# A change to a kernel

A Trainium2 kernel in raw Bass. Each change is traced through the code before it is run; then its result is given, and at the end why.

## The inputs

From the reference program:

~~~python
D_MODEL = 1024
BATCH = 1
SEQ = 256
DEPTH = 2
DEC_BATCH = 8
DEC_SEQ = 4
PAST_LEN = 2048
PAGE_SIZE = 128
D_MIX = D_MODEL
D_A = D_MIX // 4
D_B = D_MIX // 4
D_C = D_MIX // 4
D_D = D_MIX - D_A - D_B - D_C
CONV_A_W = 31
CONV_C_W = 3
CHUNK = 128
N_HEADS_B = 4
HD_B = D_B // N_HEADS_B
POOL_WINDOWS = (2, 4, 8, 16)
N_POOL_GROUPS = 4
POOL_GC = D_D // N_POOL_GROUPS
POOL_PAST = 15
D_IN = 2 * D_A + 2 * D_B + 3 * D_C + D_D
SPLIT_POINTS = (D_A, 2 * D_A, 2 * D_A + D_B, 2 * D_A + 2 * D_B, 2 * D_A + 2 * D_B + D_C,
                2 * D_A + 2 * D_B + 2 * D_C, 2 * D_A + 2 * D_B + 3 * D_C)
D_FF = (7 * D_MODEL) // 2
N_EXPERTS = 8
TOP_K = 2
MOE_BLOCK = 128
N_DENSE = (DEPTH + 1) // 2
N_MOE = DEPTH // 2
ALPHA = (2.0 * DEPTH) ** 0.25
BETA = (8.0 * DEPTH) ** -0.25
LN_EPS = 1e-5
kernel_name = "hymba_conv_gmlp_pool_deepnorm_decode"
~~~

The reference program's inputs, by name, type and shape:

~~~text
x_prompt: float32 [1, 256, 1024]
x_sample: float32 [8, 4, 1024]
state_conv_a: float32 [2, 8, 30, 256]
state_conv_c: float32 [2, 8, 2, 256]
state_pool_d: float32 [2, 8, 15, 256]
ln_in_g: float32 [1024]
ln_in_b: float32 [1024]
w_in: float32 [2, 1024, 2048]
conv_a_w: float32 [2, 31, 256]
conv_a_b: float32 [2, 256]
ln_a_g: float32 [2, 256]
ln_a_b: float32 [2, 256]
ln_v_g: float32 [2, 256]
ln_v_b: float32 [2, 256]
w_s: float32 [2, 4, 128, 128]
b_s: float32 [2, 4, 128]
conv_c_w: float32 [2, 3, 256]
w_pool: float32 [2, 4, 64, 64]
pool_scale: float32 [2, 256]
w_out: float32 [2, 1024, 1024]
ln_mix_g: float32 [2, 1024]
ln_mix_b: float32 [2, 1024]
w_ff_gate: float32 [1, 1024, 3584]
w_ff_up: float32 [1, 1024, 3584]
w_ff_down: float32 [1, 3584, 1024]
w_router: float32 [1, 1024, 8]
w_e_gate: float32 [1, 8, 1024, 3584]
w_e_up: float32 [1, 8, 1024, 3584]
w_e_down: float32 [1, 8, 3584, 1024]
ln_ffn_g: float32 [2, 1024]
ln_ffn_b: float32 [2, 1024]
~~~

## The kernel

This version passes the check below. Parts that the changes do not touch are left out, as marked.

~~~python
from contextlib import ExitStack
import numpy as np
import concourse.bass as bass
from concourse import mybir
ALU = mybir.AluOpType
ACT = mybir.ActivationFunctionType
AX_X = mybir.AxisListType.X
F32 = mybir.dt.float32
F32R = mybir.dt.float32r
I32 = mybir.dt.int32
U32 = mybir.dt.uint32
P = 128
DEPTH, D_MODEL, SEQ, DEC_BATCH, DEC_SEQ = 2, 1024, 256, 8, 4
N_SAMPLE = DEC_BATCH * DEC_SEQ
TOKENS = SEQ + N_SAMPLE
KB = D_MODEL // P
# ... lines 17 to 26 left out
TT = 3
TC = TOKENS + 2
XW = 304
TILE_ROWS = [P, P, TOKENS - 2 * P]
SLOTS = 6
SPLIT = 3
FPC = 2
CH = KB * FPC * P
GROUPS = FB // FPC
# ... lines 36 to 41 left out
W = 128
# ... lines 43 to 84 left out
def build(nc, t_in, t_out):
    ctx = ExitStack()
    with ctx:
# ... lines 88 to 134 left out
        rstd_tok = sb("rstd_tok", [P, TT])
# ... lines 136 to 141 left out
        bank = [ctx.enter_context(nc.psum_tensor(f"bank{i}", [P, 512], F32)) for i in range(8)]
# ... lines 143 to 196 left out
        h_tok_hi = over_work("h_tok_hi", [P, TT, D_MODEL])
        h_tok_lo = over_work("h_tok_lo", [P, TT, D_MODEL])
        sel = over_work("sel", [P, TT, 2 * W])
        at = 0
        def slots_of(x):
            flat = x[:, :, :].rearrange("p k t -> p (k t)")
            return flat[:, 0:2 * KB * W].rearrange("p (e k n) -> p e k n", e=2, k=KB)
        xs_hi, xs_lo = slots_of(x_hi), slots_of(x_lo)
        y_hi = [nc.alloc_sbuf_tensor_at(f"y_hi{e}", [P, KB, W], F32R, offset=o) for e, o in enumerate((ext_at, h_at))]
        y_lo = [nc.alloc_sbuf_tensor_at(f"y_lo{e}", [P, KB, W], F32R, offset=o + 4 * KB * W)
                for e, o in enumerate((ext_at, h_at))]
        y_rows = [nc.alloc_sbuf_tensor_at(f"y_rows{e}", [P, D_MODEL], F32, offset=ext_at + 4 * D_MODEL * e) for e in range(2)]
        mix_rows = [[x_rows[:, 0, :], x_rows[:, 1, :]], [y_rows[0][:, :], y_rows[1][:, :]], [x_rows[:, 0, :], x_rows[:, 1, :]]]
        tok_rows = [x_rows[:, 0, :], x_rows[:, 1, :], r_tok[:, 2, :]]
        scat = [scat, nc.alloc_sbuf_tensor_at("scat1", [P, TOKENS], F32R, offset=-(-pool_at // 128) * 128)]
        odd_hi = nc.alloc_sbuf_tensor_at("odd_hi", [P, GB * W], F32R, offset=odd_at)
        odd_lo = nc.alloc_sbuf_tensor_at("odd_lo", [P, GB * W], F32R, offset=odd_at + 4 * GB * W)
        a_hi = [v[:, 0:GB * W].rearrange("p (f n) -> p f n", f=GB) for v in (ad_hi, odd_hi)]
        a_lo = [v[:, 0:GB * W].rearrange("p (f n) -> p f n", f=GB) for v in (ad_lo, odd_lo)]
# ... lines 216 to 231 left out
        less_mean_rstd, at = part(ybuf, at, TT)
# ... lines 233 to 259 left out
        before = const("before")
# ... lines 261 to 291 left out
        mean_rstd_ready, tok_full, x_full = sem("mean_rstd_ready"), sem("tok_full"), sem("x_full")
        gb_in, rows_scaled, top_diff = sem("gb_in"), sem("rows_scaled"), sem("top_diff")
        h_tok_hi_done, h_tok_lo_done = sem("h_tok_hi_done"), sem("h_tok_lo_done")
        pad_ready, r_start = sem("pad_ready"), sem("r_start")
        counts_out = sem("counts_out")
# ... lines 297 to 316 left out
        x_hi_done, x_lo_done = sem("x_hi_done"), sem("x_lo_done")
# ... lines 318 to 332 left out
        for layer in range(DEPTH):
            for j, c in enumerate(Z_CHUNKS):
                stream.append((t_in["w_in"][layer, 0, c], z_ready, 16 * layer + FPC * (j + 1)))
            for j, c in enumerate(OUT_CHUNKS):
                whole.append(len(stream))
                done = (w_out_done, 3 * layer + j + 1) if j < 3 else (proj_ready, KB * (proj_uses + 1))
                stream.append((t_in["w_out"][layer, c, 0], *done))
            proj_uses += 1
            if layer == 0:
# ... lines 342 to 344 left out
                for g in range(GROUPS):
                    done = (down_chunk, FPC * (g + 1)) if g < GROUPS - 1 else (proj_ready, 8 * proj_uses + 8)
                    stream.append((t_in["w_ff_down"][0, g, 0], *done))
# ... lines 348 to 356 left out
        for g in range(E_GROUPS + 1):
            if g < E_GROUPS:
                item_chunks += [("gate", g, 0), ("gate", g, 1), ("up", g, 0), ("up", g, 1)]
            if g:
                item_chunks += [("down", g - 1, 0), ("down", g - 1, 1)]
        item_place = {c: p for p, c in enumerate(item_chunks)}
# ... lines 363 to 367 left out
        def before_split(p):
            return [(kind, g) for g in range(E_GROUPS) for kind, at in (
                ("silu", item_place["up", g, 1] + 2),
                ("act", item_place["up", g, 1] + 3),
                ("parts", item_place["gate", g + 1, 1] + 3 if g + 1 < E_GROUPS else CPI - 1),
            ) if min(at, CPI) == p]
        SCATTER_BANKS = [6, 7, 1, 2, 3, 0]
        SCATTERED = [(0, 0), (1, 0), (0, 1), (1, 1), (2, 0), (2, 1)]
        PARTS = len(SCATTERED)
        CUT_AHEAD = 2
        MIX_AT = [13, 15, 18, 21, 29, 31]
        SELECT_AT = [11, 12]
        def in_cuts(stage):
            return KB * ["in", "mix0", "ffn0"].index(stage)
        D_ORDER = [0, 6, 7, 4, 5, 2, 3, 1]
        DEFERRED_BIAS = [vec_at("ln_in_b"), vec_at("ln_mix_b", 0), vec_at("ln_ffn_b", 0)]
# ... lines 384 to 390 stand in the diff
            xt = t_in["x_t"].rearrange("(k p) t -> p k t", p=P)
            for half in range(2):
                sp.dma_start(h[:, 4 * half:4 * half + 4, :], xt[:, 4 * half:4 * half + 4, :]).then_inc(x_in[half], 16)
            sp.dma_start(vec[:, :], t_in["vec"]).then_inc(vec_in, 16)
            for c, (src, _, _) in enumerate(stream):
                if c == 2:
                    sp.dma_start(cst[:, :], t_in["cst"]).then_inc(cst_in, 16)
                if c >= SLOTS and c - SLOTS in whole:
                    sp.wait_ge(stream[c - SLOTS][1], stream[c - SLOTS][2])
                elif c >= SLOTS:
                    sp.wait_ge(lo_done, cut_no(c - SLOTS) + 1)
# ... lines 402 to 406 left out
            names = {"gate": "w_e_gate", "up": "w_e_up", "down": "w_e_down"}
            held = [p for p in range(SLOTS) if START + p - SLOTS in whole]
            sp.wait_ge(lo_done, CUT0)
            def load_item(i, expert):
                for p, (kind, g, half) in enumerate(item_chunks):
# ... lines 412 to 415 left out
                    w = t_in[names[kind]][0]
                    if kind == "down":
# ... lines 418 to 437 left out
        def _(pe):
            mm = nc.tensor.matmul
            def keep_warm(b, n):
                for _ in range(n):
                    mm(bank[b][:, 384:512], ones[:, :], ones[:, :], start=True, stop=True)
            def token_sums(x):
                for t in range(TT):
                    rows = TILE_ROWS[t]
                    last = mm(bank[7][0:rows, 2 * t:2 * t + 2], x[:, t * P:t * P + rows], ones[:, 0:2],
                              start=True, stop=True)
                return last
            def ln_sums(name, x, sq, ready):
                n, nb = LNS.index(name), LN_BLOCKS[name]
                summed = name in SUMMED
                if summed:
                    use = SUMMED.index(name)
                    pe.wait_ge(r_summed, (KB - 1) * (use + 1))
                    mm(bank[MEAN_BANK[name]][:, 0:TOKENS], ones[:, :], r_sums[use], start=True, stop=False)
                left = [D_ORDER[7]] if name[:3] == "mix" else list(range(KB // 2, KB))
                for b in left if summed else range(KB // 2) if name == "in" else range(nb):
                    ready(b)
                    last = mm(bank[MEAN_BANK[name]][:, 0:TOKENS], ones[:, :], x[:, b, :],
                              start=(b == 0 and not summed), stop=(b == left[-1] if summed else b == nb - 1))
                if name == "in":
                    pe.wait_ge(x_summed, KB // 2 - 1)
                    last = mm(bank[MEAN_BANK[name]][:, 0:TOKENS], ones[:, :], sq[:, 0, :], start=False, stop=True)
# ... lines 464 to 475 left out
                for t in range(TT):
                    rows = TILE_ROWS[t]
                    last = nc.tensor.transpose(bank[7][:, t * P:t * P + rows],
                                               rstd_tok[0:rows, t:t + 1].broadcast_to([rows, P]), ident[0:rows, 0:rows])
                last.then_inc(ln_spread, 1)
                yield
            def pair_sums(name, x, sq, pair, pair_sq, use):
                n = LNS.index(name)
                pe.wait_ge(pair, use)
                mm(bank[MEAN_BANK[name]][:, 0:TOKENS], ones[:, :], x, start=True, stop=True).then_inc(ln_mean, 1)
# ... lines 486 to 492 left out
                for t in range(TT):
                    rows = TILE_ROWS[t]
                    last = nc.tensor.transpose(bank[7][:, t * P:t * P + rows],
                                               rstd_tok[0:rows, t:t + 1].broadcast_to([rows, P]), ident[0:rows, 0:rows])
                last.then_inc(ln_spread, 1)
                yield
            def w_parts(out, c, at, hi, lo, first, last):
                slot = cut_no(c) % SPLIT
                w1, w2 = w_hi[slot][:, at:at + P], w_lo[slot][:, at:at + P]
                for n, (w, x) in enumerate(((w1, hi), (w1, lo), (w2, hi))):
                    ins = mm(out, w, x, start=(first and n == 0), stop=(last and n == 2), skip_group_check=True)
                return ins
            def first_k(name, outs):
                pe.wait_ge(in_hi_done, in_cuts(name) + 1)
                for out, c, at in outs:
                    for n, w in enumerate((w_hi, w_lo)):
                        mm(out, w[cut_no(c) % SPLIT][:, at:at + P], x_hi[:, 0, 0:TC], start=(n == 0), stop=False,
                           skip_group_check=True)
                pe.wait_ge(in_lo_done, in_cuts(name) + 1)
                for out, c, at in outs:
                    mm(out, w_hi[cut_no(c) % SPLIT][:, at:at + P], x_lo[:, 0, 0:TC], start=False, stop=False,
                       skip_group_check=True)
            def z_first_chunk(c0, i, norm=None):
# ... lines 516 to 520 left out
                for turn, (w, x) in enumerate(order):
# ... lines 522 to 529 left out
                    for k in range(KB):
# ... lines 531 to 536 left out
                        for n in range(FPC * i, FPC * (i + 1)):
                            at = k * FPC * P + Z_BLOCKS[n] % FPC * P
                            last = mm(bank[n][:, 0:TC], w_slots[w][:, at:at + P], x_parts[x][:, k, 0:TC],
                                      start=(turn == 0 and k == 0), stop=(turn == 2 and k == KB - 1),
                                      skip_group_check=True)
# ... lines 542 to 564 left out
            def z_block(layer, n, c0):
                if layer == 0 and n == 4:
                    c = c0 + n // FPC
                    slot, at = cut_no(c) % SPLIT, Z_BLOCKS[n] % FPC * P
                    for turn, (w, x) in enumerate(((w_hi, x_hi), (w_hi, x_lo), (w_lo, x_hi))):
                        pe.wait_ge(lo_done if turn == 2 else hi_done, cut_no(c) + 1)
                        for k in range(KB):
                            last = mm(bank[n][:, 0:TC], w[slot][:, k * FPC * P + at:k * FPC * P + at + P], x[:, k, 0:TC],
                                      start=(turn == 0 and k == 0), stop=(turn == 2 and k == KB - 1), skip_group_check=True)
# ... lines 574 to 584 left out
            def mixer(layer, c0, norm):
# ... lines 586 to 602 left out
                for b in range(MB):
                    pe.wait_ge(pooled, MB * layer + b + 1)
                    mm(bank[4 + b][:, 0:TOKENS], w_pool[:, layer, b, :], dd[:, b, :],
# ... lines 606 to 621 left out
                for b in range(MB):
                    for half in range(2):
                        head, lo = 2 * b + half, 64 * half
                        for t in range(2):
                            mm(bank[b][lo:lo + 64, t * P:(t + 1) * P], v_tok[:, t, head * 64:head * 64 + 64],
                               ws_t[:, layer, head, :], start=True, stop=True)
                        last = mm(bank[b][lo:lo + 64, SEQ:TOKENS], v_tok[0:N_SAMPLE, 2, head * 64:head * 64 + 64],
# ... lines 629 to 631 left out
                def project(d, j):
                    c = c1 + j
                    for kk in range(FPC):
                        k = Y_ORDER[j * FPC + kk]
                        at = kk * D_MODEL + d * P
                        last = mm(bank[(6 + d) % 8][:, 0:TOKENS], ring[c % SLOTS][:, at:at + P], y[:, k, :],
                                  start=(j == 0 and kk == 0), stop=(j == KB // FPC - 1 and kk == FPC - 1),
                                  skip_group_check=True)
# ... lines 640 to 651 left out
                for n, d in enumerate(EARLY):
                    project(d, 1)
                    if n == 4:
                        if layer:
                            pe.wait_ge(router_set, 4)
                            mm(bank[7][:, 300:316], ones[:, :], router_sums.rearrange("p a e -> p (a e)"), start=True,
# ... lines 658 to 660 left out
                for n, d in enumerate(EARLY):
# ... lines 662 to 735 left out
            def turn_rows(half):
                pe.wait_ge(r_ready, 2 * KB + (5 if half else KB))
                for t in range(TT):
                    rows = TILE_ROWS[t]
                    for j in range(4):
                        last = nc.tensor.transpose(bank[TURN_BANKS[half][t]][0:rows, j * P:(j + 1) * P],
# ... lines 742 to 746 left out
            for n, k in enumerate(D_ORDER):
                pe.wait_ge(r_hi_done, n + 1)
                mm(bank[1][0:2 * N_EXPERTS, 0:TOKENS], router_parts[:, k, :], x_hi[:, k, 0:TOKENS], start=(n == 0), stop=False,
                   skip_group_check=True)
            for n, k in enumerate(D_ORDER):
                pe.wait_ge(r_lo_done, n + 1)
                last = mm(bank[1][0:N_EXPERTS, 0:TOKENS], router_parts[:, k, 0:N_EXPERTS], x_lo[:, k, 0:TOKENS], start=False,
                          stop=(n == KB - 1), skip_group_check=True)
# ... lines 755 to 758 left out
            for t in range(TT):
                rows = TILE_ROWS[t]
                last = mm(bank[7][0:rows, 64 + t * 8:64 + t * 8 + 8], logit_t[0:2 * N_EXPERTS, t * P:t * P + rows],
                          two_halves[0:2 * N_EXPERTS, :], start=True, stop=True)
            last.then_inc(logits_turned, 1)
            keep_warm(1, 8)
            pe.wait_ge(chosen_ready, 1)
            mm(bank[7][:, 0:32], before[:, :], chosen_wide[:, 0:32], start=True, stop=False, skip_group_check=True)
            for t in range(1, TT + 1):
                last = mm(bank[7][:, 8 * t:32], ones[:, :], chosen_wide[:, 0:32 - 8 * t], start=False, stop=(t == TT),
                          skip_group_check=True)
# ... lines 770 to 776 stand in the diff
                    for t in range(TT):
                        pe.wait_ge(h_tok_hi_done, TT * (half + 1))
# ... lines 779 to 793 stand in the diff
                pe.wait_ge(sel_ready, TT + p)
                pe.wait_ge(row_num_set, 1)
                for e in range(2):
                    for t in range(TT):
                        last = mm(bank[7][:, 300 + 2 * e:302 + 2 * e], sel[:, t, e * W:(e + 1) * W],
                                  row_num[:, t, :], start=(t == 0), stop=(t == TT - 1))
                last.then_inc(row_sums, 1)
            def turn_pair(p, q):
                pe.wait_ge(x_rows_in, 32 * p)
                for k in range(2 * q, 2 * q + 2):
                    for e in range(2):
                        at = k % 2 * 2 * W + e * W
                        last = nc.tensor.transpose(bank[2 + q % 2][:, at:at + W], x_rows[:, e, k * P:(k + 1) * P], ident)
                last.then_inc(gathered, 1)
            def gather_one(n):
                pe.wait_ge(sel_ready, TT + PAIRS + n - N_EXPERTS)
                for k in range(KB):
                    for t in range(TT):
                        for rows in (h_tok_hi, h_tok_lo):
                            last = mm(bank[4 + k // 4][:, k % 4 * W:(k % 4 + 1) * W],
                                      rows[:, t, k * P:(k + 1) * P], sel[:, t, 0:W],
                                      start=(t == 0 and rows is h_tok_hi), stop=(t == TT - 1 and rows is h_tok_lo))
                    if k % 4 == 3:
                        last.then_inc(gathered, 1)
            def parts(out, hi, lo, w_at, columns, first, last):
                slot = (CUT0 + w_at) % SPLIT
                for n, (x, w) in enumerate(((hi, w_hi), (hi, w_lo), (lo, w_hi))):
                    ins = mm(out, x, w[slot][:, columns], start=(first and n == 0), stop=(last and n == 2),
                             skip_group_check=True)
                return ins
            gather_first()
            pe.sem_inc(chunk_done, SPLIT)
            pe.sem_inc(added, N_EXPERTS * PARTS)
            pe.sem_inc(less_mean_done, N_EXPERTS * TT)
            pe.sem_inc(scattered, (N_EXPERTS - 1) * PARTS)
            for s in (sel_w_ready, sel_turned, scat_ready):
                pe.sem_inc(s, TABLED)
            for s in (y_hi_done, y_lo_done):
                pe.sem_inc(s, 2 * TABLED)
            def item(i, e, x_from, after, x_next=None, tabled=False):
                n_scat = i if after == "one" else N_EXPERTS - 1
                def hidden(kind, g):
# ... lines 836 to 846 stand in the diff
                def turn(g):
                    pe.wait_ge(e_act, i * E_GROUPS + g + 1)
                    for f in range(GB):
                        last = nc.tensor.transpose(bank[6][:, f * W:(f + 1) * W], gate_e[:, g % 2, f * P:(f + 1) * P],
                                                   ident)
                    last.then_inc(a_turned, 1)
                def down(g, half):
                    p = item_place["down", g, half]
                    pe.wait_ge(a_lo_done, i * E_GROUPS + g + 1)
                    pe.wait_ge(lo_done, i * CPI + CUT0 + p + 1)
                    for f in range(GB // 2):
# ... lines 858 to 866 left out
                hidden("gate", 0)
                if not tabled:
                    pe.wait_ge(sel_w_ready, i + 1)
                    for t in range(TT):
                        rows = TILE_ROWS[t]
# ... lines 872 to 875 left out
                for g in range(1, E_GROUPS):
                    if g >= 2:
                        pe.wait_ge(e_act, i * E_GROUPS + g - 1)
                    hidden("gate", g)
                    if g == 3 and after == "pair":
# ... lines 881 to 887 left out
                if after == "pair":
# ... lines 889 to 891 left out
                if after == "pair":
                    for q in (2, 3):
                        pe.wait_ge(x_lo_done, 4 * x_next + q - 1)
                        turn_pair(x_next, q)
                down(E_GROUPS - 1, 1)
                if after != "one":
# ... lines 898 to 900 left out
                for q in range(2):
                    for n, (t, half) in enumerate(SCATTERED):
                        rows = TILE_ROWS[t]
# ... lines 904 to 906 left out
                        mm(out, to, y_hi[q][:, 4 * half:4 * half + 4, :], start=(q == 0), stop=False, skip_group_check=True)
                        last = mm(out, to, y_lo[q][:, 4 * half:4 * half + 4, :], start=False, stop=(q == 1),
                                  skip_group_check=True)
# ... lines 910 to 919 left out
            with pe.Fori(N_EXPERTS - 1, n_items) as i:
                item(i, 1, 2 * i, "one")
            for t in range(TT):
                rows = TILE_ROWS[t]
# ... lines 924 to 930 left out
        def _(act):
            A = nc.scalar.activation
            def v_at(name, layer, b):
                a = vec_at(name, layer) + b
                return vec[:, a:a + 1]
            def ln_squares(name, x, sq):
                for b in range(LN_BLOCKS[name]):
                    act.wait_ge(ln_xc, LN_AT[name] + b + 1)
                    A(sq[:, b, :], x[:, b, :], ACT.Square).then_inc(ln_sq, 1)
            def ln_gain(name, x, out, g, bias, func=ACT.Identity):
                for b in range(LN_BLOCKS[name]):
                    act.wait_ge(ln_xn, OUT_AT[name] + b + 1)
                    A(out[:, b, :], x[:, b, :], func, scale=vec[:, g + b:g + b + 1],
                      bias=vec[:, bias + b:bias + b + 1]).then_inc(ln_out, 1)
            def z_out(layer, n, func, *outs):
                act.wait_ge(z_scaled, 16 * layer + n + 1)
                z, bias = z_to[n][:, 0:TOKENS], z_to[n][:, TOKENS:TOKENS + 1]
                if len(outs) == 1:
                    last = A(outs[0], z, func, bias=bias)
                else:
                    A(outs[0], z[:, 0:SEQ], func, bias=bias)
                    last = A(outs[1], sample_cols(z), func, bias=bias)
                last.then_inc(z_act, 1)
            def cut(c):
# ... lines 955 to 962 left out
                A(w_hi[n % SPLIT][:, :], ring[c % SLOTS][:, :], ACT.Copy).then_inc(hi_done, 1)
            def bias_parts(bias):
                A(x_hi[:, :, TOKENS:TOKENS + 1], vec[:, bias:bias + KB].unsqueeze(2), ACT.Copy).then_inc(bias_hi, 1)
            def scaled_hi(name, x, g, first=0, last=KB):
                for b in range(first, last):
                    act.wait_ge(ln_xc, LN_AT[name] + b + 1)
                    A(x_hi[:, b, 0:TOKENS], x[:, b, :], ACT.Copy, scale=vec[:, g + b:g + b + 1]).then_inc(in_hi_done, 1)
            def finish(name, g, bias):
                for b in range(KB):
                    act.wait_ge(h_scaled, KB * DEFERRED.index(name) + b + 1)
                    A(h[:, b, :], h[:, b, :], ACT.Identity, scale=vec[:, g + b:g + b + 1],
                      bias=vec[:, bias + b:bias + b + 1]).then_inc(h_done, 1)
            def mixer(layer, c0):
                def first_taps_a():
                    act.wait_ge(z_dve, 6 * layer + 2)
                    for b in range(MB):
                        A(acc_a[:, b, 0:SEQ], ext_a[:, b, 0:SEQ], ACT.Identity, scale=v_at("conv_a_w", layer, b),
                          bias=v_at("conv_a_b", layer, b)).then_inc(first_tap_a, 1)
                def first_taps_c():
                    n_out = LEN_C - PAST_C
                    for b in range(MB):
                        act.wait_ge(z_dve, 6 * layer + 3 + b)
                        A(acc_c[:, b, 0:n_out], ext_c[:, b, 0:n_out], ACT.Copy,
                          scale=v_at("conv_c_w", layer, b)).then_inc(first_tap_c, 1)
                def sample_prods(first, last):
                    act.wait_ge(past_a, 64 * (layer + 1))
                    for tap in range(first, last):
                        for b in range(MB):
                            src, out = samples_of(ext_a, b, PAST_A, tap, tap + DEC_SEQ), prod_s[layer][b][:, :, :, tap]
                            w = v_at("conv_a_w", layer, tap * MB + b)
                            if tap == 0:
                                ins = A(out, src, ACT.Identity, scale=w, bias=v_at("conv_a_b", layer, b))
                            else:
                                ins = A(out, src, ACT.Copy, scale=w)
                            if tap == TAPS_A - 1:
                                ins.then_inc(prods, 1)
                def side_prods(n):
                    tap = DVE_TAPS + n
                    for b in range(MB):
# ... lines 1002 to 1007 left out
                        A(to, ext_a[:, b, tap:tap + SEQ], ACT.Copy, scale=v_at("conv_a_w", layer, tap * MB + b)).then_inc(side_prod, 1)
# ... lines 1009 to 1023 left out
                for b in range(MB):
                    z_out(layer, 8 + b, ACT.Identity, prompt_of(ext_d, b, POOL_PAST),
# ... lines 1026 to 1028 left out
                z_out(layer, 10, ACT.Identity, cc[:, 0, :])
                sample_prods(6, 16)
                z_out(layer, 11, ACT.Identity, cc[:, 1, :])
                ln_gain(f"v{layer}", gv, vn, vec_at("ln_v_g", layer), vec_at("ln_v_b", layer))
                for b in range(MB):
                    act.wait_ge(mapped_d, 2 * layer + b + 1)
                    A(y[:, 6 + b, :], bank[4 + b][:, 0:TOKENS], ACT.Copy,
                      scale=v_at("pool_scale", layer, b)).then_inc(y_d, 1)
                act.wait_ge(v_turned, 2 * layer + 1)
                A(v_tok[:, 0:2, :], bank[6][:, :].rearrange("p (t n) -> p t n", t=2), ACT.Copy).then_inc(v_tok_act, 1)
                act.wait_ge(v_turned, 2 * layer + 2)
                A(v_tok[0:N_SAMPLE, 2, :], bank[7][0:N_SAMPLE, 0:MB * P], ACT.Copy).then_inc(v_tok_act, 1)
# ... lines 1041 to 1061 left out
            A(w_hi[0][:, 0:CH // 2], ring[0][:, 0:CH // 2], ACT.Copy).then_inc(half_hi, 1)
# ... lines 1063 to 1072 left out
            def hidden_hi(f):
# ... lines 1074 to 1076 left out
                A(ad_hi[:, f % 2 * TOKENS:(f % 2 + 1) * TOKENS], act_d[:, f, :], ACT.Copy).then_inc(act_hi_done, 1)
            mixer(0, 0)
            scaled_hi("mix0", r, vec_at("ln_mix_g", 0))
            ln_squares("mix0", r, sq_l)
            for g in range(GROUPS):
                for f in range(FPC * g, FPC * (g + 1)):
                    act.wait_ge(gate_scaled, f + 1)
                    A(gate_d[:, f % 2, :], gate_d[:, f % 2, :], ACT.Silu,
                      bias=gate_w[:, f % 2, TOKENS:TOKENS + 1]).then_inc(silu_done, 1)
                cut(DENSE_AT + 2 * g + 3)
                cut(DENSE_AT + 2 * g + 4)
                if g == 1:
                    finish("mix0", vec_at("ln_mix_g", 0), vec_at("ln_mix_b", 0))
# ... lines 1090 to 1096 left out
                if g == 1:
                    act.wait_ge(up_ready, FB)
                    bias_parts(vec_at("ln_ffn_b", 0))
                if g:
                    cut(DOWN_AT + g + 2)
            scaled_hi("ffn0", r, vec_at("ln_ffn_g", 0))
            ln_squares("ffn0", r, sq_l)
            cut(DOWN_AT + GROUPS + 2)
            mixer(1, DOWN_AT + GROUPS)
            for n, d in enumerate(D_ORDER):
                act.wait_ge(r_ready, 2 * KB + n + 1)
# ... lines 1108 to 1130 stand in the diff
                act.wait_ge(gathered, 4 * p + q + 1)
                A(xs_hi[:, :, 2 * q:2 * q + 2, :], bank[2 + q % 2][:, :].rearrange("p (k e n) -> p e k n", k=2, e=2),
                  ACT.Copy).then_inc(x_hi_done, 1)
            def tokens_full(n, half):
                act.wait_ge(gathered, 4 * PAIRS + 2 * (n - N_EXPERTS) + half + 1)
                for k in range(4):
                    last = A(gate_e[:, half, k * W:(k + 1) * W], bank[4 + half][:, k * W:(k + 1) * W], ACT.Identity,
                             scale=v_at("ln_mix_g", 1, 4 * half + k), bias=v_at("ln_mix_b", 1, 4 * half + k))
                last.then_inc(x_full, 1)
            first_full(0)
            first_full(1)
            act.wait_ge(top_diff, 1)
            A(col[:, 2, :], col[:, 2, :], ACT.Exp).then_inc(exp_done, 1)
# ... lines 1144 to 1147 left out
            def table_result(i):
                act.wait_ge(chunk_done, i * CPI + SPLIT + CPI)
                act.wait_ge(y_rows_free, i + 1)
                for half in range(2):
                    A(y_rows[i % 2][:, 512 * half:512 * half + 512], bank[4 + half][:, :], ACT.Copy).then_inc(y_out, 1)
            def item(i, e, after, x_next=None, n_items=None, tabled=False, held=False):
                for p in range(CPI + 1):
                    for kind, g in before_split(p):
                        if kind == "silu":
                            act.wait_ge(chunk_done, i * CPI + SPLIT + item_place["gate", g, 1] + 1)
                            if g >= 2:
                                act.wait_ge(a_turned, i * E_GROUPS + g - 1)
                            A(gate_e[:, g % 2, :], bank[2 * (g % 2)][:, :], ACT.Silu).then_inc(e_silu, 1)
                        if kind == "parts":
                            act.wait_ge(a_turned, i * E_GROUPS + g + 1)
                            A(a_hi[g % 2], bank[6][:, :].rearrange("p (f n) -> p f n", f=GB),
                              ACT.Copy).then_inc(a_hi_done, 1)
                    if CUT_AHEAD <= p < CPI:
                        item_arrived(act, i, p)
                        act.wait_ge(chunk_done, i * CPI + p + 1)
                        A(w_hi[(CUT0 + p) % SPLIT][:, :], ring[(START + p) % SLOTS][:, :], ACT.Copy).then_inc(hi_done, 1)
                        if held and p == CUT_AHEAD:
                            table_result(i - 1)
                if after == "pair":
                    pair_hi(x_next, 0)
                    pair_hi(x_next, 1)
                def cut_next():
                    for p in range(CUT_AHEAD):
                        item_arrived(act, i + 1, p)
                        act.wait_ge(chunk_done, i * CPI + CPI + p + 1)
                        A(w_hi[(CUT0 + p) % SPLIT][:, :], ring[(START + p) % SLOTS][:, :], ACT.Copy).then_inc(hi_done, 1)
                if n_items is None:
                    cut_next()
                if after == "pair":
# ... lines 1182 to 1188 left out
                for half in range(2):
                    A(y_hi[e][:, 4 * half:4 * half + 4, :], bank[4 + half][:, :].rearrange("p (k n) -> p k n", k=4),
                      ACT.Copy, scale=slot_gate[:, e:e + 1]).then_inc(y_hi_done, 1)
# ... lines 1192 to 1202 left out
            with act.Fori(N_EXPERTS - 1, n_items) as i:
                item(i, 1, "one", None, n_items)
            for t in range(TT):
                rows = TILE_ROWS[t]
                act.wait_ge(less_mean_done, n_items * TT + t + 1)
                A(ring[t][0:rows, 0:D_MODEL], r_tok[0:rows, t, :], ACT.Square, bias=less_mean[0:rows, t:t + 1],
                  accum_out=sq_sum[0:rows, t:t + 1]).then_inc(tok_sq, 1)
            for b in range(0, KB, 2):
                act.wait_ge(y_turned, b + 1)
                A(h[:, b, :], bank[b][:, 0:TOKENS], ACT.Identity, scale=v_at("ln_ffn_g", 1, b),
                  bias=v_at("ln_ffn_b", 1, b)).then_inc(y_even, 1)
        @block.vector
        def _(dve):
            V = nc.vector
            def v_at(name, layer, b):
                a = vec_at(name, layer) + b
                return vec[:, a:a + 1]
# ... lines 1220 to 1234 left out
            def bias_parts(bias):
                n = DEFERRED_BIAS.index(bias)
                dve.wait_ge(bias_hi, n + 1)
                V.tensor_tensor(x_lo[:, :, TOKENS:TOKENS + 1], vec[:, bias:bias + KB].unsqueeze(2),
# ... lines 1239 to 1268 left out
            def ln_variance(name):
# ... lines 1270 to 1273 left out
                rows = TILE_ROWS[2]
# ... lines 1275 to 1280 left out
            def residual(use, before, order=range(KB), summed=None):
                dve.wait_ge(h_done, KB * (DEFERRED.index(before) + 1))
                r_sum = None if summed is None else r_sums[use]
                for n, d in enumerate(order):
# ... lines 1285 to 1295 left out
            def mixer(layer, c0):
# ... lines 1297 to 1300 left out
                for b in range(MB):
                    n = 2 + b
                    z, bias = z_to[n][:, 0:TOKENS], z_to[n][:, TOKENS:TOKENS + 1]
                    dve.wait_ge(z_scaled, 16 * layer + n + 1)
                    dve.wait_ge(z_act, 10 * layer + b + 1)
                    V.scalar_tensor_tensor(out=prompt_of(ext_a, b, PAST_A), in0=z[:, 0:SEQ], scalar=bias,
                                           in1=sig[:, b, 0:SEQ], op0=ALU.add, op1=ALU.mult)
                    V.scalar_tensor_tensor(out=samples_of(ext_a, b, PAST_A, PAST_A, PAST_A + DEC_SEQ),
                                           in0=sample_cols(z), scalar=bias, in1=sample_cols(sig[:, b, :]),
                                           op0=ALU.add, op1=ALU.mult).then_inc(z_dve, 1)
                cut(c0 + 3)
                def gated():
# ... lines 1313 to 1315 left out
                    for b in range(MB):
                        n = 12 + b
                        z, bias = z_to[n][:, 0:TOKENS], z_to[n][:, TOKENS:TOKENS + 1]
# ... lines 1319 to 1321 left out
                        V.scalar_tensor_tensor(out=prompt_of(ext_c, b, PAST_C), in0=z[:, 0:SEQ], scalar=bias,
# ... lines 1323 to 1378 left out
                def gate_c():
                    for b in range(MB):
                        n = 14 + b
                        z, bias = z_to[n][:, 0:TOKENS], z_to[n][:, TOKENS:TOKENS + 1]
# ... lines 1383 to 1572 left out
            for half in (1, 0):
                for t in range(TT):
                    rows = TILE_ROWS[t]
                    dve.wait_ge(r_turned, (0 if half else TT) + t + 1)
                    V.bn_stats(out=row_stats[0:rows, t, 6 * half:6 * half + 6],
                               in_=bank[TURN_BANKS[half][t]][0:rows, :]).then_inc(tok_stats, 1)
# ... lines 1579 to 1596 left out
            def tokens_low(*turns):
                for n in turns:
                    full, at = row_part(n)
                    dve.wait_ge(tok_full, n + 1)
                    dve.wait_ge(h_tok_hi_done, n + 1)
                    V.tensor_tensor(h_tok_lo[at], full, h_tok_hi[at].bitcast(F32), ALU.subtract).then_inc(h_tok_lo_done, 1)
# ... lines 1603 to 1655 left out
            for t in range(TT):
                V.tensor_tensor(sel[:, t, :].rearrange("p (e n) -> p e n", e=2),
                                const("slot").unsqueeze(1).broadcast_to([P, 2, W]),
                                item_pos[:, t, 0:2].unsqueeze(2).broadcast_to([P, 2, W]), ALU.is_equal).then_inc(sel_ready, 1)
            tokens_low(1, 2)
            V.tensor_copy(counts[:, :], bank[7][:, 24:32]).then_inc(counts_out, 1)
            tokens_low(3, 4, 5)
            item_g = item_gate[:, :, 0:N_EXPERTS]
            def extra_items():
# ... lines 1665 to 1690 left out
                dve.wait_ge(counts_out, 1)
# ... lines 1692 to 1710 left out
                step(V.tensor_tensor(square, const("earlier", CAND),
                                     is_extra[:, :].unsqueeze(1).broadcast_to([P, CAND, CAND]), ALU.mult))
# ... lines 1713 to 1767 left out
            def pair_lo(p, q):
                dve.wait_ge(x_hi_done, 4 * p + q + 1)
                V.tensor_tensor(xs_lo[:, :, 2 * q:2 * q + 2, :],
                                bank[2 + q % 2][:, :].rearrange("p (k e n) -> p e k n", k=2, e=2),
                                xs_hi[:, :, 2 * q:2 * q + 2, :].bitcast(F32), ALU.subtract).then_inc(x_lo_done, 1)
            def tokens_parts(n, half):
# ... lines 1774 to 1777 left out
                V.tensor_tensor(xs_lo[:, 1, 4 * half:4 * half + 4, :], full,
                                xs_hi[:, 1, 4 * half:4 * half + 4, :].bitcast(F32), ALU.subtract).then_inc(x_lo_done, 1)
            for q in range(4):
# ... lines 1781 to 1784 left out
                V.tensor_tensor(xs_lo[:, :, 2 * q:2 * q + 2, :], full, xs_hi[:, :, 2 * q:2 * q + 2, :].bitcast(F32),
                                ALU.subtract).then_inc(x_lo_done, 1)
# ... lines 1787 to 1899 left out
            def norm_rows(t):
                rows = TILE_ROWS[t]
                dve.wait_ge(tok_rstd, t + 1)
                V.tensor_scalar(r_tok[0:rows, t, :], r_tok[0:rows, t, :], less_mean[0:rows, t:t + 1],
                                rstd_tok[0:rows, t:t + 1], ALU.add, ALU.mult).then_inc(tok_normed, 1)
# ... lines 1905 to 1915 left out
        def _(pool):
            G = nc.gpsimd
            def layer_norm_root(name):
                n = LNS.index(name)
                pool.wait_ge(ln_ve, n + 1)
                G.tensor_tensor(rstd_tok[:, :], var_tok[:, :], minus_half[:, :], ALU.pow).then_inc(ln_rs, 1)
# ... lines 1922 to 1925 left out
            def load_past(layer):
                for ext, past, src, done in ((ext_a, PAST_A, "past_a", past_a), (ext_c, PAST_C, "past_c", past_c),
                                             (ext_d, POOL_PAST, "past_d", past_d)):
                    for b in range(MB):
                        v = samples_of(ext, b, past, 0, past)
                        s = t_in[src][layer, b * P:(b + 1) * P]
                        for half in range(2):
                            lo = 4 * half
                            G.dma_start(v[:, lo:lo + 4, :], s[:, lo:lo + 4, :]).then_inc(done, 16)
# ... lines 1935 to 1954 left out
            def store_rows(layer, ext, past, name, done):
                for b in range(MB):
                    G.dma_start(t_out[name + "_p"][layer, b * P:(b + 1) * P], ext[:, b, SEQ:SEQ + past]).then_inc(done, 16)
                    G.dma_start(t_out[name + "_s"][layer, b * P:(b + 1) * P],
                                samples_of(ext, b, past, DEC_SEQ, DEC_SEQ + past)).then_inc(done, 16)
            for layer in range(DEPTH):
# ... lines 1961 to 1988 left out
                if layer + 1 == DEPTH:
# ... lines 1990 to 2001 left out
                    G.tensor_tensor(rstd_tok[:, :], var_tok[:, :], minus_half[:, :], ALU.pow).then_inc(mix_rstd, 1)
# ... lines 2003 to 2005 left out
                    G.dma_start(token_rows[TOKENS:TT * P, :], h_tok_hi[TILE_ROWS[2]:P, 2, :].bitcast(F32)).then_inc(rows_out, 16)
# ... lines 2007 to 2012 left out
                    def fetch(out, at, done, n=TT * P):
                        G.indirect_dma_start(out=out, out_offset=None, in_=token_rows[0:n, :],
                                             in_offset=bass.IndirectOffsetOnAxis(at, 0)).then_inc(done, 16)
                    for i in range(TABLED):
# ... lines 2017 to 2023 left out
                        G.dma_start(token_rows[at:at + W, :], y_rows[i % 2][:, :]).then_inc(y_rows_out, 16)
# ... lines 2025 to 2068 left out
    c["earlier"] = np.tile(np.tril(np.ones((CAND, CAND)), -1).reshape(-1), (P, 1))
# ... lines 2070 to 2072 left out
def kernel(**inputs):
# ... lines 2074 to 2077 left out
    rows = np.concatenate([x["x_prompt"].reshape(SEQ, D_MODEL), x["x_sample"].reshape(N_SAMPLE, D_MODEL)])
# ... lines 2079 to 2088 left out
    bias = np.concatenate([x["b_s"], x["b_s"], np.tile(x["b_s"][:, :, :DEC_SEQ], (1, 1, DEC_BATCH))], axis=2)
# ... lines 2090 to 2115 left out
~~~

## The check

Each version is built for the chip and then run in the instruction-level simulator with its race detector on. The run must end, and the outputs must be finite and agree with the reference within bounds. A version can fail by a data race, a semaphore race, a deadlock, NaN or inf, wrong values, a read of memory that it has not written, or a refusal by the build. The simulator fills memory that was never written with NaN and refuses most reads of bytes that still belong to an earlier tile.

## Change 1, to the kernel above

~~~diff
--- before.py
+++ after.py
@@ -384,7 +384,6 @@
         MEAN_BANK = {n: 7 if n[0] == "a" else 6 for n in LNS}
         TURNS = [(t, half) for half in range(2) for t in range(TT)]
         TURN_BANKS = [[2, 3, 0], [6, 4, 5]]
-        FIRST_BANKS = [0, 1, 2, 3, 6, 4, 5, 7]
         block = ctx.enter_context(nc.Block())
         @block.sync
         def _(sp):
@@ -770,7 +769,7 @@
             last.then_inc(pos_ready, 1)
             keep_warm(1, 4)
             def first_bank(k):
-                return bank[FIRST_BANKS[k]][:, 0:2 * W]
+                return bank[k // 2][:, k % 2 * 2 * W:(k % 2 + 1) * 2 * W]
             def gather_first():
                 pe.wait_ge(pad_ready, 2)
                 for half in range(2):
@@ -779,15 +778,13 @@
                         if half == 0:
                             pe.wait_ge(sel_ready, t + 1)
                         for k in range(4 * half, 4 * half + 4):
-                            if k == KB - 1 and t == 0:
-                                pe.wait_ge(counts_out, 1)
-                            mm(first_bank(k), h_tok_hi[:, t, k * P:(k + 1) * P], sel[:, t, :], start=(t == 0), stop=False,
-                               skip_group_check=True)
+                            mm(first_bank(k), h_tok_hi[:, t, k * P:(k + 1) * P], sel[:, t, :],
+                               start=(t == 0 and k % 2 == 0), stop=False, skip_group_check=True)
                     for k in range(4 * half, 4 * half + 4):
                         for t in range(TT):
                             pe.wait_ge(h_tok_lo_done, TT * half + t + 1)
                             last = mm(first_bank(k), h_tok_lo[:, t, k * P:(k + 1) * P], sel[:, t, :], start=False,
-                                      stop=(t == TT - 1), skip_group_check=True)
+                                      stop=(t == TT - 1 and k % 2 == 1), skip_group_check=True)
                         if k % 2:
                             last.then_inc(gathered, 1)
             def number_rows(p):
@@ -836,11 +833,13 @@
                     out = bank[2 * (g % 2) + (kind == "up")][:, 0:GC]
                     for half in range(2):
                         p = item_place[kind, g, half]
-                        if kind == "gate" and g == 0:
-                            pe.wait_ge(x_lo_done, x_from + (half + 1 if after == "one" else 2 * half + 2))
                         pe.wait_ge(lo_done, i * CPI + CUT0 + p + 1)
+                        if kind == "gate" and g == 0 and after == "one":
+                            pe.wait_ge(x_lo_done, x_from + half + 1)
                         for k in range(KB // 2):
                             kk = half * (KB // 2) + k
+                            if kind == "gate" and g == 0 and after != "one" and kk % 2 == 0:
+                                pe.wait_ge(x_lo_done, x_from + kk // 2 + 1)
                             last = parts(out, xs_hi[:, e, kk, :], xs_lo[:, e, kk, :], p, slice(k * GC, (k + 1) * GC),
                                          kk == 0, kk == KB - 1)
                         last.then_inc(chunk_done, 1)
@@ -1108,23 +1107,31 @@
                 A(x_hi[:, d, 0:TOKENS], r[:, d, :], ACT.Copy).then_inc(r_hi_done, 1)
             act.wait_ge(st_v, 128)
             act.wait_ge(mean_rstd_ready, 1)
-            for n, (t, half) in enumerate(TURNS):
+            def row_full(t, half):
                 rows = TILE_ROWS[t]
-                if n == 2:
+                A(tok_rows[t][0:rows, half * 512:(half + 1) * 512], bank[TURN_BANKS[half][t]][0:rows, :], ACT.Identity,
+                  scale=rstd_tok[0:rows, t:t + 1], bias=less_mean_rstd[0:rows, t:t + 1]).then_inc(tok_full, 1)
+            def row_hi(t, half):
+                rows = TILE_ROWS[t]
+                A(h_tok_hi[0:rows, t, half * 512:(half + 1) * 512], bank[TURN_BANKS[half][t]][0:rows, :], ACT.Identity,
+                  scale=rstd_tok[0:rows, t:t + 1], bias=less_mean_rstd[0:rows, t:t + 1]).then_inc(h_tok_hi_done, 1)
+            for t in range(TT):
+                if t == 2:
                     act.wait_ge(logits_ready, 1)
                     act.wait_ge(pad_ready, 2)
-                for out, done in ((tok_rows[t][0:rows, half * 512:(half + 1) * 512], tok_full),
-                                  (h_tok_hi[0:rows, t, half * 512:(half + 1) * 512], h_tok_hi_done)):
-                    A(out, bank[TURN_BANKS[half][t]][0:rows, :], ACT.Identity, scale=rstd_tok[0:rows, t:t + 1],
-                      bias=less_mean_rstd[0:rows, t:t + 1]).then_inc(done, 1)
+                row_full(t, 0)
+                row_hi(t, 0)
+            for t in range(TT):
+                row_hi(t, 1)
+            for t in range(TT):
+                row_full(t, 1)
             def first_full(q):
                 act.wait_ge(gathered, q + 1)
                 if q >= 2:
                     act.wait_ge(x_lo_done, q - 1)
                 for k in range(2):
-                    c = 2 * q + k
                     last = A(gate_e[:, q % 2, k * 2 * W:(k + 1) * 2 * W],
-                             bank[FIRST_BANKS[c]][:, 0:2 * W], ACT.Identity, scale=v_at("ln_mix_g", 1, 2 * q + k),
+                             bank[q][:, k * 2 * W:(k + 1) * 2 * W], ACT.Identity, scale=v_at("ln_mix_g", 1, 2 * q + k),
                              bias=v_at("ln_mix_b", 1, 2 * q + k))
                 last.then_inc(x_full, 1)
             def pair_hi(p, q):
~~~

### Trace

1. Hunks in order.
 - `FIRST_BANKS` is removed.
 - `first_bank(k)` becomes half of bank `k // 2`, with columns 0:256 for even k and 256:512 for odd k.
 - `gather_first` loses `pe.wait_ge(counts_out, 1)`. It sets `start` only for t 0 with even k, and `stop` only for t 2 with odd k.
 - `hidden` moves its `x_lo_done` wait. Items not `"one"` now wait per pair of k blocks, and `"one"` items wait after `lo_done`.
 - On ACT the loop over `TURNS` becomes `row_full`/`row_hi`: interleaved for half 0, then three `row_hi` and three `row_full` for half 1.
 - `first_full` reads `bank[q]`.

2. Names. The two printed uses of `FIRST_BANKS`, in `first_bank` and `first_full`, are both rewritten. `TURNS` stays defined. Each matmul output is 256 fp32, or 1 KiB; two fill one 2 KiB bank exactly, so no output crosses a bank.

3. Start flags, since two accumulations now share each bank. The Trainium skill's PSUM page says a starting matmul clears the written bits of the whole 2 KiB bank in the quadrants it writes, and that a later matmul overwrites where the bit is clear.
 - Half 0, t 0: k=0 starts in bank 0, columns 0:256, clearing the whole bank. k=1 has `start=False` and meets clear bits in 256:512, so it overwrites. k=2 and k=3 do the same in bank 1.
 - t 1 and t 2 have no start anywhere, so they add. The lo pass over k=0..3 has no start either.
 - Half 1, t 0: k=4 starts bank 2 and k=6 starts bank 3; neither touches banks 0 and 1.
 Could a start follow data that it should keep? Even k precedes odd k at t 0, and that is the only start in the bank, so no partial sum is lost. The disjoint-columns condition holds.

4. Stop flags. Columns of even k never receive a stop of their own. The same page says stop has no effect on hardware, and `skip_group_check=True` is on these calls. The printed `pos_ready` code also stops only on `bank[7][:, 24:32]` of a group begun over 0:32. The missing stop changes no value.

5. Who held banks 0 to 3 before the gather? `TURN_BANKS[0]` is [2, 3, 0], read by `bn_stats` and ACT.
 - The first gather write goes to bank 0 after `h_tok_hi_done >= 3`. ACT now runs full(0,0), hi(0,0), full(1,0), hi(1,0), full(2,0), hi(2,0), so the third increment follows every ACT read of banks 2, 3 and 0.
 - ACT began these after `mean_rstd_ready`, which stands after the statistics; its producer is left out and is unchanged.
 - Bank 1 holds router logits and `keep_warm` output. `keep_warm` is TensorE and precedes the gather in issue order, and the skill says matmuls complete in program order. The old gather also wrote bank 1 at this stage, as k=1.
 - Banks 2 and 3 are now written only in half 1, after `h_tok_hi_done >= 6`, later than before.

6. Half 1 of the rows: is `tok_full` still safe with `row_hi` ahead of `row_full`? `tokens_low` waits for both `tok_full, n + 1` and `h_tok_hi_done, n + 1`. Both semaphores still count in order n=0..5: (0,0), (1,0), (2,0), (0,1), (1,1), (2,1). At n=3, `tok_full >= 4` needs full(0,1), which now follows hi(2,1), and `h_tok_hi_done` is 6 by then. Each count still names the right row. Totals remain six each. The `logits_ready` and `pad_ready` waits still stand before the first access to row tile 2.

7. `h_tok_hi_done >= 6` used to imply that ACT had finished with banks 6, 4 and 5; now it does not, as three `row_full` reads follow. The new gather writes only banks 2 and 3 in half 1. The next printed writers of 6, 4 and 5 are `turn` and `down`, inside an item. Before leaving `gather_first`, PE waits `h_tok_lo_done, TT * half + t + 1`, at most 6. DVE gives the sixth only after `tok_full >= 6`. An explicit chain therefore orders every later TensorE write after those reads.

8. The removed `counts_out` wait. It protected `V.tensor_copy(counts[:, :], bank[7][:, 24:32])` from the old k=7 write to bank 7. No gather write now reaches bank 7. The next printed write there is `number_rows(p)`, which waits `sel_ready, TT + p`. `x_rows_in, 32 * p` in `turn_pair` suits p from 1, so `sel_ready >= 4` is needed, beyond the three increments printed before the copy. The fourth comes from a later DVE instruction, and `dve.wait_ge(counts_out, 1)` is printed in the `extra_items` region between. The call placement is left out. The skill gives VectorE a strict FIFO queue, so the bank 7 read precedes, on what is shown.

9. `first_full(q)` waits `gathered, q + 1`. PE increments after k=1, 3, 5 and 7. At q=0 ACT reads bank 0 columns 0:256 and 256:512 while PE goes on in bank 1. At q=1 it reads bank 1 while PE writes 2 and 3; q=2 reads bank 2 while PE may be finishing bank 3. No same-bank overlap arises. Destination slices and the gain and bias index `2 * q + k` match `first_bank`.

10. First item: `hidden("gate", 0)` writes bank 0. With x_from 0 the waits are `x_lo_done` 1 (kk=0), 2 (kk=2), 3 (kk=4), 4 (kk=6). Previously the first write waited for 2. Is 1 enough to free bank 0? `x_lo_done` 1 follows DVE's use of `full` for q=0, produced by `first_full(0)`, which read both halves of bank 0. Under the new packing bank 0 holds only q=0, so 1 suffices; under the old packing, q=0 used banks 0 and 1. The up chunk writes bank 1 after both gate halves, so after 4, and gate 1 writes bank 2 later still.

11. Operands: kk=0 and 1 read `xs_hi`/`xs_lo` blocks 0 and 1, written for q=0; kk=6 and 7 need q=3, count 4. For a later pair, `pair_lo(p, q)` makes the count 4p+q+1, which fits x_from 4p; the calls are left out, but the old limit x_from+4 equals the new one. Turned pairs sit in banks 2 and 3, while gate 0 and up 0 write banks 0 and 1, so the earlier start collides with nothing. For `"one"`, the value x_from + half + 1 is unchanged.

12. Deadlock. Within each half the same final counts are awaited: 2 and 4 formerly, 1, 2 and 3, 4 now, with `lo_done` merely first. No chunk is held behind a count that the old code did not require before that chunk. On ACT no wait was added. `first_full(2)` needs `x_lo_done` 1, which needs no gate matmul.

13. Weighing. The riskiest new access is the gate 0 write to bank 0 at `x_lo_done` 1; the packing of q=0 wholly into bank 0, read by `first_full(0)` before that count, closes it. The shared-bank start is closed by `start=(t == 0 and k % 2 == 0)`. The reordered bank 6, 4, 5 reads are closed by the `h_tok_lo_done` wait. What remains open is the left-out use of `counts_out`, `tok_full` and the item calls. The forecast is a pass.

Verdict before the run: it passes the check (chance of passing: 85 in 100).

### Result

The version passed the check.

## Why change 1 passed

A near version failed with a data race:

~~~text
PsumBankConflict: PSUM bank conflict (core 0): PE WRITE(bank6) and the earlier Activation READ(bank6) both use PSUM bank 6, partitions 0-31, and nothing orders them: the earlier instruction is Activation instruction #424 and engine PE is only synchronized with Activation instructions through #423.
Prior Instruction I-10149 : ACT Activation out=[dt.float32@x_rows_53_set+512:[[2048, 128], [1, 512]]] in=[dt.float32@bank6_set:[[512, 128], [1, 512]], dt.float32@ybuf_set+1018:[[2304, 128], [1, 1]], dt.float32@rstd_tok_set:[[3, 128], [1, 1]], 0] func=ActivationFunctionType.Identity  update:S[tok_full]++1
[cut]
~~~

From that version to this one:

~~~diff
--- before.py
+++ after.py
@@ -385,5 +385,4 @@
         TURNS = [(t, half) for half in range(2) for t in range(TT)]
         TURN_BANKS = [[2, 3, 0], [6, 4, 5]]
-        FIRST_BANKS = [0, 1, 2, 3, 6, 4, 5, 7]
         block = ctx.enter_context(nc.Block())
         @block.sync
@@ -771,5 +770,5 @@
             keep_warm(1, 4)
             def first_bank(k):
-                return bank[FIRST_BANKS[k]][:, 0:2 * W]
+                return bank[k // 2][:, k % 2 * 2 * W:(k % 2 + 1) * 2 * W]
             def gather_first():
                 pe.wait_ge(pad_ready, 2)
@@ -780,13 +779,11 @@
                             pe.wait_ge(sel_ready, t + 1)
                         for k in range(4 * half, 4 * half + 4):
-                            if k == KB - 1 and t == 0:
-                                pe.wait_ge(counts_out, 1)
-                            mm(first_bank(k), h_tok_hi[:, t, k * P:(k + 1) * P], sel[:, t, :], start=(t == 0), stop=False,
-                               skip_group_check=True)
+                            mm(first_bank(k), h_tok_hi[:, t, k * P:(k + 1) * P], sel[:, t, :],
+                               start=(t == 0 and k % 2 == 0), stop=False, skip_group_check=True)
                     for k in range(4 * half, 4 * half + 4):
                         for t in range(TT):
                             pe.wait_ge(h_tok_lo_done, TT * half + t + 1)
                             last = mm(first_bank(k), h_tok_lo[:, t, k * P:(k + 1) * P], sel[:, t, :], start=False,
-                                      stop=(t == TT - 1), skip_group_check=True)
+                                      stop=(t == TT - 1 and k % 2 == 1), skip_group_check=True)
                         if k % 2:
                             last.then_inc(gathered, 1)
@@ -1134,7 +1131,6 @@
                     act.wait_ge(x_lo_done, q - 1)
                 for k in range(2):
-                    c = 2 * q + k
                     last = A(gate_e[:, q % 2, k * 2 * W:(k + 1) * 2 * W],
-                             bank[FIRST_BANKS[c]][:, 0:2 * W], ACT.Identity, scale=v_at("ln_mix_g", 1, 2 * q + k),
+                             bank[q][:, k * 2 * W:(k + 1) * 2 * W], ACT.Identity, scale=v_at("ln_mix_g", 1, 2 * q + k),
                              bias=v_at("ln_mix_b", 1, 2 * q + k))
                 last.then_inc(x_full, 1)
~~~

The weak place is ACT's new order. `row_hi` runs for all three tiles of half 1 before any `row_full(t, 1)`, so `h_tok_hi_done` at 6 no longer shows that ACT has finished with banks 6, 4 and 5.

The near version kept `FIRST_BANKS = [0, 1, 2, 3, 6, 4, 5, 7]`. After `pe.wait_ge(h_tok_hi_done, TT * (half + 1))`, the k=4 matmul wrote bank 6. The message's ACT instruction reads bank6, writes x_rows at +512 and updates `tok_full`: it is `row_full(0, 1)`, #424. PE was synchronized only through #423, by that order `row_hi(2, 1)`.

Here `return bank[k // 2][:, k % 2 * 2 * W:(k % 2 + 1) * 2 * W]` sends half 1 to banks 2 and 3, whose ACT reads ended with half 0. Bank 7 is free of the gather too, so the dropped `counts_out` wait is not needed for it.

Sharing a bank is kept right by `start=(t == 0 and k % 2 == 0)`. The Trainium skill's PSUM page says a start clears the written bits of the whole bank in the quadrants written; the only start comes before the odd k's first write, which overwrites.

The deciding rule, same bank and partitions with nothing ordering them, comes from the message; the skill also calls a TensorE write against a ScalarE read a collision. Chip behaviour: not run.

The trace in hindsight. The forecast was right. Step 7 decided it: it saw that `h_tok_hi_done` at 6 leaves three `row_full` reads of banks 6, 4 and 5 pending, and that half 1 of the gather now writes banks 2 and 3. The near run confirms that hazard on bank 6. Step 3 rightly closed the shared-bank start.

Some closings rest on left-out lines: the output banks of `down` in step 7, the fourth `sel_ready` increment and the call of `number_rows` in step 8, and the first item's `x_from` and the DVE read of `full` in step 10. The pass settles these for the simulator only.

To carry over. When a reorder moves some reads of a PSUM bank behind the increment that a writer on another engine waits for, list the banks that writer touches right after the wait; when two accumulations that are open at once are packed into one bank over the same partitions, check that only the first matmul there starts.
